# A change to a kernel

A Trainium2 kernel in raw Bass. Each change is traced through the code before it is run; then its result is given, and at the end why.

## The inputs

From the reference program:

~~~python
D_MODEL = 2048
BATCH = 1
SEQ = 256
DEPTH = 2
GRID_W = 64
CTX_LEN = 256
ROPE_THETA = 10000.0
Q_BLOCK = 128
LN_EPS = 1e-6
RMS_EPS = 1e-6
A_HEADS = 8
A_Q_LORA = 768
A_KV_LORA = 512
A_NOPE = 128
A_ROPE = 64
A_V = 128
A_SCALE = (A_NOPE + A_ROPE) ** -0.5
B_HEADS = 8
B_KV_HEADS = 2
B_GROUP = B_HEADS // B_KV_HEADS
B_HEAD_DIM = 128
B_SCALE = B_HEAD_DIM ** -0.5
A_WIDTH = A_HEADS * A_V
B_WIDTH = B_HEADS * B_HEAD_DIM
ATTN_WIDTH = A_WIDTH + B_WIDTH
ATTN_IN = A_Q_LORA + A_KV_LORA + A_ROPE + B_WIDTH + 2 * B_KV_HEADS * B_HEAD_DIM + ATTN_WIDTH
C_EXPAND = 2
C_WIDTH = C_EXPAND * D_MODEL
C_GROUPS = 16
C_GROUP_DIM = C_WIDTH // C_GROUPS
N_EVEN = (DEPTH + 1) // 2
N_ODD = DEPTH // 2
DEEPNORM_ALPHA = (2.0 * DEPTH) ** 0.25
DEEPNORM_BETA = (8.0 * DEPTH) ** -0.25
DEPTH_2 = 1
MIX_WIDTH = D_MODEL
HEAD_DIM = 128
DELTA_WIDTH = MIX_WIDTH // 2
N_DELTA_HEADS = DELTA_WIDTH // HEAD_DIM
DILATED_WIDTH = MIX_WIDTH - DELTA_WIDTH
N_BRANCH = 3
ATTN_BLOCK = 128
def setup_inputs(seed=0):
    out = dict(first_inputs(seed))
    for name, value in second_inputs(seed + 1).items():
        if name != "x":
            out[name + "_2"] = value
    return out
def setup_inputs(seed=0):
    import zlib
    import numpy as np
    out = dict(_drawn_inputs(seed))
    spreads = {}
    factors = {'ctx': 8.0,
     'c_ctx': 4.612,
     'ada_b': 8.0,
     'w_in_attn': 2.682,
     'wq_b': 8.0,
     'q_lora_norm': 8.0,
     'kv_lora_norm': 8.0,
     'wkv_b': 3.773,
     'q_norm_b': 8.0,
     'k_norm_b': 8.0,
     'norm_mix_w_2': 3.936,
     'delta_norm_w_2': 6.729,
     'norm_ffn_w_2': 11.956,
     'norm_final_w_2': 7.927}
    for name, (base, spread) in spreads.items():
        noise = np.random.default_rng([zlib.crc32(name.encode()), seed]).standard_normal(out[name].shape)
        drawn = base * np.exp(spread * noise) if base else spread * noise
        out[name] = __import__('jax').numpy.asarray(drawn.astype(out[name].dtype))
    for name, factor in factors.items():
        out[name] = (out[name] * factor).astype(out[name].dtype)
    return out
~~~

## The kernel

This version passes the check below. Parts that the changes do not touch are left out, as marked.

~~~python
from contextlib import ExitStack
import itertools
import math
import numpy as np
import concourse.bass as bass
from concourse import mybir
F32 = mybir.dt.float32
F32R = mybir.dt.float32r
I32 = mybir.dt.int32
ALU = mybir.AluOpType
ACT = mybir.ActivationFunctionType
AX = mybir.AxisListType
D = 2048
KT = 16
# ... lines 15 to 50 left out
def constants():
# ... lines 52 to 71 left out
    first = [("cosA", ca), ("sinA", sa), ("cosB", cb), ("sinB", sb), ("rot", rot)]
# ... lines 73 to 92 left out
    return {"base": blocks(base), "first": blocks(first), "fft": blocks(fft), "dil": blocks(dil), "delta": blocks(delta)}
# ... lines 94 to 98 left out
ENDS = (("oA", 3), ("oF", 1, 3), ("oM", 3), ("oX", 1, 3))
class Linear:
    def __init__(self, name, w, kts, segs, outs, split, rows=0, roll=0):
# ... lines 102 to 114 left out
        self.us = []
MIXER = [("qkv", 2), ("qkv", 3), ("z", 0), ("z", 1), ("qkv", 0), ("qkv", 1), ("qkv", 4), ("qkv", 5)]
# ... lines 117 to 119 left out
PAIR = (("fg", 0, 0), ("fg", 0, 1))
# ... lines 121 to 123 left out
ATT_FIRST = [(("oA", b), n) for b, n in FIRST]
OUT_FIRST = [(("oM", b), n) for b, n in FIRST]
def plan():
# ... lines 127 to 136 left out
    add("kpe", w, KT, [(1280, 64), (2624, 256)], [(64, T)] * 2 + full * 4)
    add("qb1", w, KT, [(1856, 512)], full * 4)
    add("kb", w, KT, [(2368, 256)], full * 4)
    for b in (2, 3, 0, 1):
        add(("gate", b), w, KT, [(2880 + 512 * b, 512)], full * 4)
    for p in range(4):
        add(("wq", p), ("wq_b", 0), 6, [(384 * p, 384)], [(128, T), (128, T), (64, T), (64, T)])
        add(("wkv", p), ("wkv_b", 0), 4, [(512 * p, 512)], [(128, 512)] * 2 + full * 4)
    for b in range(4):
        add(("oA", b), ("w_out_attn", 0), KT, [(512 * b, 512)], full * 4, roll=8)
    w = ("w_in_fourier", 0)
    for half in range(2):
        for b in range(4):
            add(("fg", half, b), w, KT, [(4096 + 2048 * half + 512 * b, 512)], full * 4)
        for b in range(4 * half, 4 * half + 4):
            add(("fu", b), w, KT, [(512 * b, 512)], [(128, 512)] * 2)
        for b in range(4):
            add(("oF", half, b), ("w_out_fourier", 0), KT, [(512 * b, 512)], full * 4, rows=2048 * half)
    w = ("w_in_2", 0)
    for hf in range(4):
        for x, base in (("q", 4128), ("k", 4128 + 3072), ("v", 4128 + 6144)):
            add(("d" + x, hf), w, KT, [(base + 1024 * br + 256 * hf, 256) for br in range(3)], full * 6)
    add("ab", w, KT, [(4096, 32)], [(32, T)])
    for name, b in MIXER:
        add((name, b), w, KT, [((3072 if name == "z" else 0) + 512 * b, 512)], full * 4)
    for b in range(4):
        add(("oM", b), ("w_out_2", 0), KT, [(512 * b, 512)], full * 4, roll=8)
    for half in range(2):
        for b in range(11 * half, 11 * half + 11):
            add(("ff", b), ("w_ffn_in_2", 0), KT, [(256 * b, 256), (5632 + 256 * b, 256)], full * 4)
        for b in range(4):
            add(("oX", half, b), ("w_ffn_out_2", 0), 22, [(512 * b, 512)], full * 4, rows=2816 * half)
    lin = {L.name: L for L in ls}
    head = []
    for q in range(4):
        head += [(("ada", b), n) for b in (q, 4 + q) for n in range(4)]
        for p in ((), (0,), (1,), (2, 3))[q]:
            head += [("cq", 2 * p), ("cq", 2 * p + 1), ("qb0", p)]
    head += [("ckv", n) for n in range(4)]
    begun = {name for name, _ in head}
    order = list(head)
    for L in ls:
        if L.name == PAIR[0]:
            order += [(name, n) for n in range(L.n) for name in PAIR]
        elif L.name in (ATT_FIRST[0][0], OUT_FIRST[0][0]):
            order += ATT_FIRST if L.name == ATT_FIRST[0][0] else OUT_FIRST
        elif L.name not in begun and L.name not in (PAIR[1], ATT_FIRST[2][0], OUT_FIRST[2][0]):
            order += [(L.name, n) for n in range(L.n)]
    units = []
    for name, n in order:
        L = lin[name]
        L.us.append(len(units))
        assert len(L.us) == n + 1
        units.append((L, L.cuts[n], L.cuts[n + 1]))
    assert all(len(L.us) == L.n for L in ls)
    return lin, units, head
LIN, UNITS, HEAD = plan()
OFFSETS = [0]
for _L, _a, _b in UNITS:
    OFFSETS.append(OFFSETS[-1] + 128 * (_b - _a) * _L.width)
LATER = [(0, b) for b in range(8, 12)] + [(1, b) for b in range(12)]
def pack_units(inputs):
    out = np.empty(OFFSETS[-1], np.float32)
    for u, (L, k0, k1) in enumerate(UNITS):
        w = np.asarray(inputs[L.w[0]])[L.w[1]]
        r0 = L.rows + 128 * ((k0 + L.roll) % L.kts)
        rows = np.concatenate([w[r0:r0 + 128 * (k1 - k0), c:c + n] for c, n in L.segs], axis=1)
        k = k1 - k0
        out[OFFSETS[u]:OFFSETS[u + 1]] = rows.reshape(k, 128, L.width).transpose(1, 0, 2).reshape(-1)
    return out
def pack_later(inputs):
    w = np.asarray(inputs["ada_w"])
    out = np.empty((len(LATER), 8, 128, 1024), np.float32)
    for n, (layer, blk) in enumerate(LATER):
        v = w[layer][:, 512 * blk:512 * blk + 512].reshape(8, 2, 128, 512)
        out[n] = v.transpose(0, 2, 1, 3).reshape(8, 128, 1024)
    return out
def pack_columns(inputs):
    return np.ascontiguousarray(np.concatenate(
        [np.asarray(inputs[src], np.float32).reshape(n, 128).T for _, src, n in COLUMNS], axis=1))
# ... lines 217 to 229 stand in the diff
                ends.setdefault(u + 2, []).append(n // 8)
            n += 1
            if n == 96:
                credit = 0.0
                break
    assert n == 128 and min(u for u, ns in steps.items() if 96 in ns) >= fg
    return steps, ends
LATER_STEPS, LATER_ENDS = plan_later()
RAW_OF = [u % 6 if u < len(HEAD) - 4 else u % SLOTS for u in range(len(UNITS))]
HIGH_OF = [u % 4 if u < len(HEAD) - 4 else u % HIGH for u in range(len(UNITS))]
def before(of):
    last, out = {}, []
    for u, b in enumerate(of):
        out.append(last.get(b))
        last[b] = u
    return out
RAW_BEFORE, HIGH_BEFORE = before(RAW_OF), before(HIGH_OF)
MOMENT_SLOT = {2: 2, 3: 3, 6: 0, 7: 1}
NORM_SLOT = {5: 2, 6: 3, 10: 0, 11: 1}
TURN_SLOT = {6: (2, 0), 7: (2, 2), 8: (3, 0), 9: (3, 2), 12: (0, 0), 13: (0, 2), 14: (1, 0), 15: (1, 2)}
COPY_SLOT = {s + 1: name[1] for s, (name, n) in enumerate(HEAD) if name[0] == "ada" and n == 3}
ADA_SLOT = {s + (blk != 7): blk for s, blk in COPY_SLOT.items()}
LAST_BLOCK = dict(zip((4, 1, 5, 2, 6, 3, 7), (0, 4, 1, 5, 2, 6, 3)))
H_SLOT = {12: 0, 18: 1, 29: 2, 39: 3}
CTX_SLOT = {20: 0, 23: 1, 32: 2, 40: 3}
class Tally:
    def __init__(self, handle):
        self.handle, self.held, self.value = handle, {}, {}
    def restart(self):
        self.held = {}
    def up(self, sem, *names, by=1):
        self.held[sem] = self.held.get(sem, 0) + by
        for n in names:
            self.value[n] = (sem, self.held[sem])
        return self.handle(sem), by
    def now(self, sem):
        return self.handle(sem), self.held.get(sem, 0)
class Banks:
    def __init__(self):
        self.where = {}
        self.restart()
    def restart(self):
        self.turn, self.holds = {}, {}
    def claim(self, ring, name):
        i = self.turn.get(ring, 0)
        self.turn[ring] = i + 1
        b = ring[i % len(ring)]
        before = self.holds.get(b)
        self.holds[b] = name
        self.where[name] = b
        return b, before
GROUPS = [(0, 1), (1, 1)] + [(i, 2) for i in range(2, 16, 2)]
NORM_AHEAD = {"n1": (("fg", 0, 0), [3, 5, 6, 8]), "n2": (("dq", 0), [2, 4, 6, 8]), "n3": (("ff", 0), [2, 5])}
LINS = (0, 1, 2, 3, 4)
SIDE = (5, 6, 7)
ALLB = (0, 1, 2, 3, 4, 5, 6, 7)
OUTB = (4, 5, 6, 7)
TAIL = (0, 1, 2, 3)
class Blank:
    def then_inc(self, sem, n):
        return self
    def wait_ge(self, sem, n):
        return self
    def dma_start(self, *a, **k):
        return self
    def matmul(self, *a, **k):
        return self
    def transpose(self, *a, **k):
        return self
    def copy(self, *a, **k):
        return self
    def mul(self, *a, **k):
        return self
    def activation(self, *a, **k):
        return self
    def tensor_copy(self, *a, **k):
        return self
    def tensor_tensor(self, *a, **k):
        return self
    def tensor_scalar(self, *a, **k):
        return self
    def scalar_tensor_tensor(self, *a, **k):
        return self
    def tensor_reduce(self, *a, **k):
        return self
    def reciprocal(self, *a, **k):
        return self
    def memset(self, *a, **k):
        return self
# ... lines 319 to 326 left out
def under(first, rates, second):
    for n in rates:
        run_on(first, n)
        run_on(second)
        yield
def program(nc, a, out, cmaps):
    with ExitStack() as ctx:
# ... lines 334 to 368 left out
        class Region:
            def __init__(self, base, size):
                self.base, self.size, self.at = base, size, 0
            def place(self, *dims):
# ... lines 373 to 375 left out
                assert self.at <= self.size, (self.at, self.size)
# ... lines 377 to 379 left out
            def const(self, name):
                cols, width = cmaps[name]
                v = self.take(width)
                named = {k: v[:, c:c + n] for k, (c, n) in cols.items()}
# ... lines 384 to 405 left out
        assert K.at <= end
# ... lines 407 to 435 left out
        fc = R.const("first")
# ... lines 437 to 446 left out
        assert R.at <= R.size - UNIT
# ... lines 448 to 468 left out
        assert R.at <= R.size - UNIT
# ... lines 470 to 479 left out
        assert R.at <= mix_at + 8 * T
# ... lines 481 to 538 left out
        def first_unit(name):
            return LIN[name].us[0]
# ... lines 541 to 554 left out
        def pe_unit(e, name, n, held, operands, ready=None):
            L = LIN[name]
            u, k0, k1 = L.us[n], L.cuts[n], L.cuts[n + 1]
            e.wait_ge(*at("lo", u) if L.split else at("landed", u))
            sets = [(q, x) for q, members in enumerate(L.groups) for x in range(len(members))]
            steps = [(kt, q, x) for kt in range(k0, k1) for q, x in sets]
            by_output = n == L.n - 1 and name in ENDS
            if by_output:
# ... lines 563 to 565 left out
                steps = [(kt, q, x) for q, x in sets for kt in range(k0, k1)]
            for kt, q, x in steps:
# ... lines 568 to 574 left out
                first, last = kt == 0 and x == 0, kt == L.kts - 1
                if L.split:
                    hi = unit_cut(high[HIGH_OF[u]][1], u)[:, kt - k0, :]
                    lo = unit_cut(raw[RAW_OF[u]][1], u)[:, kt - k0, :]
                    mm(e, o, *operands(kt, i, hi, 0), first, False)
                    mm(e, o, *operands(kt, i, hi, 1), False, False)
                    ins = mm(e, o, *operands(kt, i, lo, 0), False, last)
                else:
                    w = unit_cut(raw[RAW_OF[u]][0], u)[:, kt - k0, :]
                    ins = mm(e, o, *operands(kt, i, w), first, last)
                names = [("ps", "lin", name, q)] if last and x == len(L.groups[q]) - 1 else []
                if (kt, q, x) == steps[-1]:
# ... lines 587 to 589 left out
            for blk in LATER_ENDS.get(u, []):
                pe_later_end(e, blk, u)
        def pe_linear(e, name, operands, ready=None, side=None, rate=1):
            held = {}
            for n in range(LIN[name].n):
                pe_unit(e, name, n, held, operands, ready)
                run_on(side, rate[n] if isinstance(rate, list) else rate)
        def pe_pair(e, names, operands, ready):
            held = ({}, {})
            for n in range(LIN[names[0]].n):
                for x, name in enumerate(names):
                    pe_unit(e, name, n, held[x], operands, ready)
        def pe_later_end(e, n, u):
            o = claim(e, SIDE if u < LIN[("oA", 0)].us[0] else SIDE[0:2], "later", n)
# ... lines 604 to 618 left out
        def pe_ada_unit(e, blk, n, held):
            u = LIN[("ada", blk)].us[n]
# ... lines 621 to 682 left out
        def pe_qk(e):
# ... lines 684 to 686 left out
            e.wait_ge(*at("const first"))
# ... lines 688 to 750 left out
        def pe_sums(e, name, b, tmps, Z):
            for q in (2 * b, 2 * b + 1):
# ... lines 753 to 758 left out
                for j in range(2):
                    i = 2 * q + j
                    for t in range(2):
                        first, last = i + t == 0, i == KT - 1
                        if Z is not None:
                            e.wait_ge(*at(name, "in", i))
                            mm(e, o[:, 8 * t:8 * t + 4], X[:, i, t * 128:(t + 1) * 128], Z["cx"][:, i, :], first, last)
                            ins = mm(e, o[:, 8 * t + 4:8 * t + 6], tmps[q % 2][:, j * T + t * 128:j * T + (t + 1) * 128], Z["cq"][:, i, :],
                                     False, last)
                        else:
                            ins = mm(e, o[:, 8 * t:8 * t + 1], tmps[q % 2][:, j * T + t * 128:j * T + (t + 1) * 128], mean[:, 0:1], first, last)
# ... lines 770 to 969 left out
        def pe_level_6(e, dr, n):
            U4 = mats(UU, dr, n)
            o = claim(e, ALLB, "last", dr, n)
# ... lines 973 to 980 left out
            ins.then_inc(*up("pe_delta", ("ps", "last", dr, n)))
# ... lines 982 to 1083 left out
        def tensor_program(e):
# ... lines 1085 to 1106 left out
            for p in range(4):
                pe_linear(e, ("wq", p), of_cq, lambda kt: [("c split", 0)] if p == 0 and kt == 0 else [], attention, WQ_RATE[p])
                pe_linear(e, ("wkv", p), of_ckv, lambda kt: [("c split", 1)] if p == 0 and kt == 0 else [], attention, WKV_RATE[p])
                e.wait_ge(*at("out", "lin", ("wq", p), 1))
# ... lines 1111 to 1113 left out
            held = {("oA", 0): {}, ("oA", 1): {}}
# ... lines 1115 to 1123 left out
            for b in (2, 3):
                pe_linear(e, ("oA", b), of_y, None, side, [3 - b, 0, 1, 1])
# ... lines 1126 to 1131 left out
            for half in range(2):
                for b in range(0 if half else 2, 4):
                    pe_linear(e, ("fg", half, b), of_H, None, side)
# ... lines 1135 to 1198 left out
        def act_pair(e, names):
            for n in range(LIN[names[0]].n):
                for name in names:
                    act_hi(e, LIN[name].us[n] + 2)
        def act_units(e, name, side=None, rate=1, upto=len(UNITS)):
            L = LIN[name]
            for n in range(L.n):
                if L.split:
                    act_hi(e, min(L.us[n] + 2, upto))
# ... lines 1208 to 1239 left out
        def act_more_loads(e):
            act_const(e, "first", fc)
# ... lines 1242 to 1246 left out
        def act_head_side(e, s):
# ... lines 1248 to 1260 left out
            if s == LIN["ckv"].us[0] - 1:
                for q in range(3):
                    act_out(e, "cq", q, cq[:, 2 * q:2 * q + 2, :], pair)
            if s == LIN["ckv"].us[0]:
# ... lines 1265 to 1332 left out
        def act_attention(e):
            for i in range(NATT + 4):
                if i < NATT:
                    scale = A_SCALE if att[i][0] < 8 else B_SCALE
                    if i == 0:
                        e.wait_ge(*at("used", LIN["kb"].us[1]))
# ... lines 1339 to 1404 left out
        def act_ahead(e, name, g):
            f, steps = NORM_AHEAD[name]
            if g in steps:
                act_hi(e, first_unit(f) + 2 + steps.index(g))
# ... lines 1409 to 1537 left out
        def act_y(e, l, dr):
            for n in range(4):
# ... lines 1540 to 1543 left out
                elif dr == 1:
                    e.wait_ge(*at("ps", "last", 0, n))
# ... lines 1546 to 1555 left out
        def act_delta(e, conv):
            e.wait_ge(*at("used", LIN[MIXER[-1]].us[3]))
# ... lines 1558 to 1581 left out
            first = first_unit(("oM", 0))
            act_hi(e, first)
# ... lines 1584 to 1588 left out
            act_hi(e, first + 1)
# ... lines 1590 to 1592 left out
            act_hi(e, first + 2)
            act_head_root(e, "osum", 2, 1.0 / 128)
            act_hi(e, first + 4)
# ... lines 1596 to 1600 left out
        def act_ffn(e, b):
# ... lines 1602 to 1609 left out
            if half == 1 and b == 11:
                e.wait_ge(*at("used", LIN[("oX", 0, 3)].us[5]))
            e.copy(acthi[:, i:i + 2, :], act[:, i:i + 2, :]).then_inc(*up("act_ffn", ("act hi", b)))
            yield
        def scalar_program(e):
# ... lines 1615 to 1649 left out
            for p in range(4):
                act_units(e, ("wq", p), attention, WQ_RATE[p])
                act_out(e, ("wq", p), 0, qn[:, 2 * p:2 * p + 2, :], pair)
                act_out(e, ("wq", p), 1, qp[0:64, 2 * p:2 * p + 2, :], lambda b: two(b[0:64, :]))
# ... lines 1654 to 1661 left out
            e.wait_ge(*at("used", LIN[("wkv", 3)].us[0]))
            e.dma_start(X[:, :, :], a["x_turned"].rearrange("p (a b) -> p a b", a=KT)).then_inc(*up("x_turned", ("x turned",), by=16))
            for x, (name, n) in enumerate(ATT_FIRST):
                act_hi(e, LIN[name].us[n] + 2)
# ... lines 1666 to 1676 left out
            for b in (2, 3):
                act_units(e, ("oA", b), side, [3 - b, 1, 1, 0])
# ... lines 1679 to 1685 left out
            for half in range(2):
                for b in range(4):
                    if half or b > 1:
                        act_units(e, ("fg", half, b), act_sines(e) if half == 0 and b == 2 else side)
                    run_on(side, 99)
                    side = None
                    for q in range(2):
                        i = 4 * b + 2 * q
                        if half == 1 and b + q == 0:
                            e.wait_ge(*at("used", LIN[("oF", 0, 3)].us[3]))
                        e.wait_ge(*at("ps", "lin", ("fg", half, b), q))
                        e.activation(fy[:, i:i + 2, :], pair(ps("lin", ("fg", half, b), q)), ACT.Silu).then_inc(
                            *up("act_out", ("out", "lin", ("fg", half, b), q)))
# ... lines 1699 to 1723 left out
                act_units(e, ("dk", hf), itertools.chain(act_none(3), pairs), [1, 1, 1, 1, 1, 0, 0, 1])
                for br in range(3):
                    act_out(e, ("dk", hf), br, dk[f][:, 2 * br:2 * br + 2, :], pair)
                act_units(e, ("dv", hf), itertools.chain(act_none(3), pairs), [1, 1, 1, 1, 1, 0, 0, 0])
                run_on(pairs, 99)
                for br in range(3):
                    act_out(e, ("dv", hf), br, dv[f][:, br, :, :], pair)
                pairs = act_dilated(e, hf)
            act_units(e, "ab", pairs)
            act_out(e, "ab", 0, abT, lambda b: b[0:32, 0:T])
            conv = act_conv(e)
            side = under(pairs, [1] * 32, under(conv, [0] + CONV_RATE, act_delta_ahead(e)))
            n = 0
            for name, b in MIXER:
                act_units(e, (name, b), side, upto=first_unit(("oM", 0)) - 1)
                for q in range(2):
                    if name == "z":
                        i = 4 * b + 2 * q
                        e.wait_ge(*at("ps", "lin", ("z", b), q))
                        e.activation(z[:, i:i + 2, :], pair(ps("lin", ("z", b), q)), ACT.Silu).then_inc(
                            *up("act_out", ("out", "lin", ("z", b), q)))
                        continue
                    if n >= 4:
                        e.wait_ge(*at("conv", TILES[2 * (n - 4) + 1]))
                    if b == 4 and q == 0:
                        e.wait_ge(*at("ps", "hrs", "dlk"))
                    e.wait_ge(*at("ps", "lin", ("qkv", b), q))
                    for x in range(2):
                        t = 4 * b + 2 * q + x
                        e.mul(qkv[:, t, :], ps("lin", ("qkv", b), q)[:, x * T:x * T + T], V("conv", 48 + t)).then_inc(*up("act_out"))
                    act_out(e, ("qkv", b), q, cstage[:, n % 4, :], whole)
                    n += 1
            act_delta(e, conv)
            side = act_squares_of(e, "n3", 0, tmpX)
            for name, n in OUT_FIRST:
                act_hi(e, LIN[name].us[n] + 2)
            run_on(side)
            side = itertools.chain(side, act_squares_of(e, "n3", 1, tmpX))
            for b in (2, 3):
                act_units(e, ("oM", b), side, [3 - b, 1, 1, 0])
                side = act_squares_of(e, "n3", b, tmpX)
            run_on(side, 99)
            act_root_of_sums(e, "n3")
            for g in range(len(GROUPS)):
                e.wait_ge(*at("n3", "h", g))
                act_h_high(e, "h3", g)
                act_ahead(e, "n3", g)
            side = None
            for half in range(2):
                for b in range(11 * half, 11 * half + 11):
                    act_units(e, ("ff", b), side)
                    for q in range(2):
                        n = 2 * b + q
                        if n >= 4:
                            e.wait_ge(*at("fconv", n - 4, 1))
                        act_out(e, ("ff", b), q, cst[n % 4][:, :], whole)
                    side = act_ffn(e, b)
                for b in range(4):
                    act_units(e, ("oX", half, b), side, [1, 1, 1, 1, 1, 1] if b == 0 else [0, 1, 1, 1, 0, 1])
                    side = None
                    if half == 1:
                        side = itertools.chain(act_squares_of(e, "n4", b, tmpX), act_weighed(e, b) if b < 3 else ())
            for _ in range(2):
                run_on(side)
                act_weigh(e, 3, (12, 13) if _ == 0 else (14, 15))
            act_root_of_sums(e, "n4")
            e.wait_ge(*at("result scale"))
            for b in (3, 0, 1, 2):
                o = osb[4 + b]
                if b == 3:
                    e.wait_ge(*at("ps", "fT", 1, 3))
                e.mul(o, ps("fT", 1, 3)[:, :] if b == 3 else o, sm[:, 25:26]).then_inc(*up("act_norm", ("stored row", 4 + b)))
            for b in (3, 0, 1, 2):
                e.wait_ge(*at("stored row", 4 + b))
                e.dma_start(out[0, 128:256, b * 512:(b + 1) * 512], osb[4 + b]).then_inc(*up("out_dma_act", ("out stored", 1), by=16))
            e.wait_ge(*at("out stored", 1))
        def dve_lo(e, upto):
            for u in range(ahead_dve[0], min(upto + 1, len(UNITS))):
                if UNITS[u][0].split:
                    e.wait_ge(*at("hi", u))
# ... lines 1804 to 1813 stand in the diff
                for name in names:
                    dve_lo(e, LIN[name].us[n] + 2)
                    dve_after(e, LIN[name].us[n])
        def dve_units(e, name, side=None, rate=1, upto=len(UNITS)):
            L = LIN[name]
# ... lines 1819 to 1826 stand in the diff
            for kt in range(2):
                w, s = own[:, n % 2, kt, :], cv[:, 2 * (n % 8) + kt, 0:1]
                if n % 8 + kt == 0:
                    e.wait_ge(*(at("ps", "later", n // 8 - 2) if n >= 16 else at("cv")))
                    ins = e.tensor_scalar(o, w, s, None, ALU.mult)
                else:
                    e.wait_ge(*now("dve_ada"))
                    ins = e.scalar_tensor_tensor(o, w, s, o, ALU.mult, ALU.add)
                ins.then_inc(*up("dve_ada", ("later summed", n)))
        def dve_mod_end(e, layer, blk, n, src, *names):
            bias = V("ada_b", 48 * layer + 4 * blk, 4).unsqueeze(2).to_broadcast([128, 4, n])
            m = mod[layer][:, 4 * blk:4 * blk + 4, 0:n]
            e.tensor_tensor(m, src[:, 0:4 * n].rearrange("p (m n) -> p m n", n=n), bias, ALU.add).then_inc(
                *up("dve_mod", ("mod", layer, blk), *names))
            if 4 <= blk < 8:
                e.wait_ge(*now("dve_mod"))
                e.tensor_scalar(m, m, 1.0, None, ALU.add).then_inc(*up("dve_mod", ("mod", layer, blk)))
        def dve_later_end(e, n):
            e.wait_ge(*at("ps", "later", n))
            dve_mod_end(e, *LATER[n], 1, ps("later", n), ("out", "later", n))
        def dve_moments(e, tt):
            e.wait_ge(*at("x landed", tt))
            for g in range(4):
                e.bn_stats(st[:, tt, g, :], srcs[tt][:, g * 512:(g + 1) * 512]).then_inc(*up("dve_head"))
            e.wait_ge(*now("dve_head"))
            e.bn_aggr(mv[:, tt, :], st[:, tt, :, :]).then_inc(*up("dve_head", ("moments", tt)))
        def dve_scale(e, tt):
            e.wait_ge(*at("deviation", tt))
            e.reciprocal(rs[:, tt, :], rs[:, tt, :]).then_inc(*up("dve_head"))
            e.wait_ge(*now("dve_head"))
            e.scalar_tensor_tensor(nb[:, tt, :], mv[:, tt, 0:1], -1.0, rs[:, tt, :], ALU.mult, ALU.mult).then_inc(
                *up("dve_head", ("scale", tt)))
        def dve_head(e):
            e.wait_ge(*at("cv hi"))
            e.tensor_tensor(cvr[:, :, 2:4], cv, cvr[:, :, 0:2].bitcast(F32), ALU.subtract).then_inc(*up("dve_head", ("cv split",)))
            for s, (name, n) in enumerate(HEAD):
                late = s >= 38
                if not late:
                    dve_lo(e, s + (3 if s < 44 else 2))
                if s in MOMENT_SLOT:
                    dve_moments(e, MOMENT_SLOT[s])
                if s - 2 in MOMENT_SLOT:
                    dve_scale(e, MOMENT_SLOT[s - 2])
                if s in ADA_SLOT:
                    blk = ADA_SLOT[s]
                    e.wait_ge(*at("columns"))
                    e.wait_ge(*at("ps", "adaT", blk))
                    dve_mod_end(e, 0, blk, 2, ps("adaT", blk), ("out", "adaT", blk))
                if s - 1 in H_SLOT:
                    dve_h(e, H_SLOT[s - 1])
                if s in CTX_SLOT:
                    dve_hc_modulate(e, CTX_SLOT[s])
                if s - 2 in CTX_SLOT:
                    dve_hc(e, CTX_SLOT[s - 2])
                if late:
                    dve_lo(e, s + (3 if s < 44 else 2))
                dve_after(e, s)
        def dve_h(e, q):
            e.wait_ge(*at("h hi", q))
            v = slice(4 * q, 4 * q + 4)
            e.tensor_tensor(HLr[:, v, :], HL[:, v, :], HLhi[:, v, :].bitcast(F32), ALU.subtract).then_inc(*up("dve_h", ("h", q)))
        def dve_hc_modulate(e, q):
            e.wait_ge(*at("out", "xh", 1, 3))
            e.wait_ge(*now("dve_mod"))
            for x in range(4 * q, 4 * q + 4):
                v = HC[:, x, :]
                e.tensor_scalar(v, v, mod[0][:, 16 + x, 1:2], mod[0][:, x, 1:2], ALU.mult, ALU.add).then_inc(
                    *up("dve_h", ("ctx modulated", q)))
        def dve_hc(e, q):
            e.wait_ge(*at("hc hi", q))
            v = slice(4 * q, 4 * q + 4)
            e.tensor_tensor(HCr[:, v, :], HC[:, v, :], HChi[:, v, :].bitcast(F32), ALU.subtract).then_inc(*up("dve_h", ("hc", q)))
        def dve_rms_cols(e, name, tiles, n, gain):
            for _ in range(len(tiles) // 2):
                yield
            e.wait_ge(*at("out", "rms", name))
            e.reciprocal(sqA[:, 0:n], sqA[:, 0:n]).then_inc(*up("dve_norm"))
            yield
            e.wait_ge(*now("dve_norm"))
            for i, v in enumerate(tiles):
# ... lines 1907 to 1918 left out
        def dve_rope(e, name, m, n, v, cos, sin):
# ... lines 1920 to 1923 left out
            e.wait_ge(*at("const first"))
# ... lines 1925 to 1982 left out
        def dve_out(e, name, layer, col0, into):
            L = LIN[name]
# ... lines 1985 to 2025 left out
        def dve_norm(e, name, Z, h, layer):
# ... lines 2027 to 2081 left out
            last = len(GROUPS)
            for g in range(1, last + 2):
                if g < last:
                    dve_scaled(e, name, g)
                if g - 1 < last:
# ... lines 2087 to 2131 left out
        def dve_ahead(e, name, g):
            f, steps = NORM_AHEAD[name]
            if g in steps:
                dve_lo(e, first_unit(f) + 2 + steps.index(g))
        def dve_fourier(e, blk):
            half = blk // 4
            yield
            for gi in range(3):
# ... lines 2140 to 2144 left out
                if gi < 2:
# ... lines 2146 to 2151 left out
                    e.wait_ge(*at("out", "lin", ("fg", half, blk % 4), gi))
# ... lines 2153 to 2184 left out
        def dve_halves(e, x, hf):
            for br in range(3):
# ... lines 2187 to 2192 left out
                e.tensor_tensor(two(rt[n % 2][0:32, :]), two(ps("half", x, hf, br)[0:32, :]),
                                sin2.unsqueeze(1).to_broadcast([32, 2, T]), ALU.mult).then_inc(
                    *up("dve_dil", ("out", "half", x, hf, br), ("sin part", n)))
# ... lines 2196 to 2317 left out
        def dve_turned_back(e):
            e.wait_ge(*at("solved"))
            e.wait_ge(*at("used", LIN[MIXER[-1]].us[3]))
# ... lines 2321 to 2338 left out
        def dve_level_6(e, dr):
            for n in range(4):
                o = ps("last", dr, n)
                v = mats(VV, 1, n)[:, :, 0:64] if dr else mats(UU, 0, n)[0:64, :, 64:128]
                e.wait_ge(*at("ps", "last", dr, n))
                e.tensor_tensor(v, v, v4(o[:, 0:256] if dr else o[0:64, 0:256]), ALU.subtract).then_inc(
                    *up("dve_delta", ("out", "last", dr, n), ("inverse", dr, n)))
# ... lines 2346 to 2371 left out
        def dve_delta(e, conv):
# ... lines 2373 to 2398 left out
                e.tensor_tensor(v4(rhs[1][:, n, :]), vv, c4(bt[:, c, 8 + 4 * hf:12 + 4 * hf]), ALU.mult).then_inc(
                    *up("dve_delta", *([("rhs", 1, n)] if n < 2 else [])))
            for n in (0, 1):
                dve_new_v(e, n)
            for dr in range(2):
                for n in (2, 3):
                    dve_rhs(e, dr, n)
            for n in (2, 3):
                dve_new_v(e, n)
            first = first_unit(("oM", 0))
            dve_lo(e, first)
            dve_mix_low(e, (4, 5, 6, 7))
            dve_lo(e, first + 2)
            dve_head_rstd(e, "osum", 2)
            dve_lo(e, first + 3)
            for p in range(4):
                dve_apply(e, "osum", p, osum[:, 2 * p:2 * p + 2, :], V("dn"))
            for p in range(4):
                v = osum[:, 2 * p:2 * p + 2, :]
                e.wait_ge(*at("applied", "osum", p))
                e.wait_ge(*at("out", "lin", ("z", p // 2), p % 2))
                e.tensor_tensor(v, v, z[:, 2 * p:2 * p + 2, :], ALU.mult).then_inc(*up("dve_delta", ("mixed z", p)))
            dve_lo(e, first + 4)
            dve_mix_low(e, (0, 1, 2, 3))
        def dve_mix_low(e, qs_):
            for q in qs_:
                e.wait_ge(*at("mix hi", q))
                e.tensor_tensor(mixlo[:, 2 * q:2 * q + 2, :], mixed[:, 2 * q:2 * q + 2, :], Hhi[:, 2 * q:2 * q + 2, :].bitcast(F32),
                                ALU.subtract).then_inc(*up("dve_delta", ("mix split", q)))
        def dve_ffn(e, b):
            i, half = 2 * (b % 11), b // 11
            for x in range(2):
                n = 2 * b + x
                e.wait_ge(*at("out", "lin", ("ff", b), x))
                for j in range(2):
                    f = 44 * x + 2 * b + j
                    dve_taps(e, cvt[n % 4][:, j * T:(j + 1) * T], cst[n % 4][:, j * T:(j + 1) * T], lambda y: V("fconv", 88 * y + f), 3,
                             "dve_conv", ("fconv", n, j))
                yield
            v = act[:, i:i + 2, :]
            if b == 11:
                e.wait_ge(*at("used", LIN[("oX", 0, 3)].us[5]))
            e.wait_ge(*at("fsilu", b))
            e.wait_ge(*at("fconv", 2 * b + 1, 1))
            e.tensor_tensor(v, two(cvt[(2 * b) % 4][:, :]), two(cvt[(2 * b + 1) % 4][:, :]), ALU.mult).then_inc(*up("dve_ffn", ("fact", b)))
            yield
            e.wait_ge(*at("act hi", b))
            e.tensor_tensor(actlo[:, i:i + 2, :], v, acthi[:, i:i + 2, :].bitcast(F32), ALU.subtract).then_inc(
                *up("dve_ffn", ("act split", half, b % 11)))
            yield
        def vector_program(e):
            ahead_dve[0] = 0
            nhalf[0] = 0
            dve_head(e)
            side = dve_norms_first(e)
            dve_units(e, "kpe", side, 2)
            dve_units(e, "qb1", side, 2)
            run_on(side, 99)
            side = dve_qk(e)
            dve_units(e, "kb")
            dve_units(e, ("gate", 2), side, 3)
            dve_units(e, ("gate", 3), side, 3)
            run_on(side, 99)
            attention = dve_attention(e)
            dve_units(e, ("gate", 0), attention, 2)
            dve_units(e, ("gate", 1), attention, 2)
            for p in range(4):
                dve_units(e, ("wq", p), attention, WQ_RATE[p])
                dve_units(e, ("wkv", p), attention, WKV_RATE[p])
                if p == 2:
                    e.wait_ge(*at("ps", "tv", 15))
                if p == 3:
                    dve_y_low(e, (4, 5, 6, 7, 0, 1))
                for i in range(2):
                    e.wait_ge(*at("used", LIN[("gate", 1)].us[3]))
                    e.wait_ge(*at("ps", "lin", ("wkv", p), 2 + i))
                    e.tensor_copy(va_[p // 2][:, 2 * i:2 * i + 2, 256 * (p % 2):256 * (p % 2) + 256],
                                  two(ps("lin", ("wkv", p), 2 + i)[:, :])).then_inc(
                        *up("dve_out", ("out", "lin", ("wkv", p), 2 + i), ("va", p)))
                dve_rope(e, ("qp", p), 64, 512, qp[0:64, 2 * p:2 * p + 2, :].rearrange("p a b -> p (a b)"),
# ... lines 2479 to 2487 stand in the diff
                    dve_factors(e, "n1", 0, n1)
                if x in (5, 7):
                    dve_out(e, name, 0, 32, ("n1", "in"))
                if x == 5:
                    dve_totals(e, "n1", n1)
            for b in (2, 3):
                dve_units(e, ("oA", b))
                dve_out(e, ("oA", b), 0, 32, ("n1", "in"))
            dve_norm(e, "n1", n1, "h1", 0)
            e.tensor_scalar(X[:, :, :], X[:, :, :], ALPHA, None, ALU.mult).then_inc(*up("dve_out"))
            dve_pair(e, PAIR)
            side = None
            for half in range(2):
                for b in range(4):
                    if half or b > 1:
                        dve_units(e, ("fg", half, b), dve_angles(e) if half == 0 and b == 2 else side)
                    run_on(side, 99)
                    side = None
                for b in range(4 * half, 4 * half + 4):
                    dve_units(e, ("fu", b), side)
                    run_on(side, 99)
                    side = dve_fourier(e, b)
                for b in range(4):
                    dve_units(e, ("oF", half, b), side)
                    run_on(side, 99)
                    side = None
                    dve_out(e, ("oF", half, b), 1, 32, ("n2", "in") if half else ("x half",))
                    if half == 1 and b == 0:
                        dve_totals(e, "n2", n2)
                if half == 0:
                    dve_factors(e, "n2", 1, n2)
            dve_norm(e, "n2", n2, "h2", 1)
            pairs = iter(())
            for hf in range(4):
                dve_units(e, ("dq", hf), pairs, [1, 0, 0, 1, 0, 0, 1, 0])
                dve_units(e, ("dk", hf), itertools.chain(dve_halves(e, "q", hf), pairs), [1, 1, 1, 1, 1, 0, 0, 1])
                dve_units(e, ("dv", hf), itertools.chain(dve_halves(e, "k", hf), pairs), [1, 1, 1, 1, 1, 0, 0, 0])
                run_on(pairs, 99)
                pairs = dve_dilated(e, hf)
            dve_units(e, "ab", pairs)
            conv = dve_conv(e)
            side = under(pairs, [1] * 32, under(conv, CONV_RATE, dve_delta_ahead(e)))
            for name in MIXER:
                dve_units(e, name, side, upto=first_unit(("oM", 0)) - 1)
            dve_delta(e, conv)
            for x, (name, n) in enumerate(OUT_FIRST):
                dve_lo(e, LIN[name].us[n] + 2)
                if x in (5, 7):
                    dve_out(e, name, None, 0, ("n3", "in"))
            for b in (2, 3):
                dve_units(e, ("oM", b))
                dve_out(e, ("oM", b), None, 0, ("n3", "in"))
            dve_rms_rows(e, "n3", n3, "h3")
            side = None
            for half in range(2):
                for b in range(11 * half, 11 * half + 11):
                    dve_units(e, ("ff", b), side)
                    side = dve_ffn(e, b)
                for b in range(4):
                    dve_units(e, ("oX", half, b), side, [1, 1, 1, 1, 1, 1])
                    side = None
                    dve_out(e, ("oX", half, b), None, 0, ("n4", "in") if half else ("x3",))
            dve_rms_rows(e, "n4", None, None)
            e.wait_ge(*now("dve_norm"))
            for b in (3, 0, 1, 2):
                o = osb[b]
                if b == 3:
                    e.wait_ge(*at("ps", "fT", 0, 3))
                e.wait_ge(*at("out", "fT", 0, 2))
                e.tensor_scalar(o, ps("fT", 0, 3)[:, :] if b == 3 else o, sm[:, 24:25], None, ALU.mult).then_inc(
                    *up("dve_norm", ("stored row", b)))
        def gpsimd_program(e):
            for n in range(128):
                if n > 1:
                    e.wait_ge(*at("later summed", n - 2))
                else:
                    e.wait_ge(*at("used", max(u for u in range(len(HEAD) - 4) if RAW_OF[u] == 5)))
                e.dma_start(own[:, n % 2, :, :], a["later"][n // 8, n % 8].rearrange("p (k c) -> p k c", k=2)).then_inc(
                    *up(f"own_half{n % 2}", ("own landed", n), by=16))
            n = 0
            for hf in range(4):
                for x, buf in (("q", dq), ("k", dk)):
                    for br in range(3):
# ... lines 2571 to 2575 left out
                        e.wait_ge(*at("sin part", n))
# ... lines 2577 to 2583 left out
            us = LIN[MIXER[-1]].us
            e.wait_ge(*at("used", us[2]))
            e.memset(VV[:, 0:24, :], 0.0).then_inc(*up("pool_delta", ("zero",)))
            e.wait_ge(*at("used", us[3]))
# ... lines 2588 to 2623 left out
def kernel(**inputs):
# ... lines 2625 to 2633 left out
    for name, (cols, v) in constants().items():
        arrays["const_" + name] = v
        cmaps[name] = (cols, v.shape[1])
    aps = {name: nc.dram_tensor("in_" + name, v.shape, mybir.dt.from_np(v.dtype), kind="ExternalInput").ap()
           for name, v in arrays.items()}
    out = nc.dram_tensor("out_0", (1, 256, 2048), F32, kind="ExternalOutput").ap()
    program(nc, aps, out, cmaps)
    r = run_bass_kernel_spmd(nc, [{"in_" + name: v for name, v in arrays.items()}], core_ids=[0])
    return r.results[0]["out_0"]
~~~

## The check

Each version is built for the chip and then run in the instruction-level simulator with its race detector on. The run must end, and the outputs must be finite and agree with the reference within bounds. A version can fail by a data race, a semaphore race, a deadlock, NaN or inf, wrong values, a read of memory that it has not written, or a refusal by the build. The simulator fills memory that was never written with NaN and refuses most reads of bytes that still belong to an earlier tile.

## Change 1, to the kernel above

~~~diff
--- before.py
+++ after.py
@@ -217,13 +217,13 @@
 def plan_later():
     steps, ends = {}, {}
     first, n = LIN["ckv"].us[0], 0
-    wq, oA, last, fg = LIN[("wq", 0)].us[0], LIN[("oA", 0)].us[0], LIN[("oA", 2)].us[3], LIN[("fg", 0, 2)].us[0]
+    last, fg = LIN[("oA", 2)].us[3], LIN[("fg", 0, 2)].us[0]
     credit = 0.0
     for u in range(first, len(UNITS)):
         if n == 128 or last < u < fg or (n == 96 and u < fg):
             continue
-        credit += 2.0 if u < first + 13 else 1.5 if u < wq else 2.5 if u < oA else 1.5 if u < fg else 1.0
-        while n < 128 and credit >= 1:
+        credit += 96 / (last + 1 - first) if u < fg else 1.0
+        while n < 128 and credit > 0.999:
             credit -= 1
             steps.setdefault(u, []).append(n)
             if n % 8 == 7:
@@ -1804,10 +1804,10 @@
                     e.tensor_tensor(unit_view(raw[RAW_OF[u]][1], u), unit_view(raw[RAW_OF[u]][0], u),
                                     unit_view(high[HIGH_OF[u]][1], u).bitcast(F32), ALU.subtract).then_inc(*up("w_lo", ("lo", u)))
             ahead_dve[0] = max(ahead_dve[0], upto + 1)
-        def dve_after(e, u):
-            for n in LATER_STEPS.get(u, []):
+        def dve_after(e, u, part=None):
+            for n in LATER_STEPS.get(u, [])[0 if part != 1 else 1:1 if part == 0 else None]:
                 dve_later(e, n)
-            for blk in LATER_ENDS.get(u, []):
+            for blk in LATER_ENDS.get(u, []) if part != 1 else []:
                 dve_later_end(e, blk)
         def dve_pair(e, names):
             for n in range(LIN[names[0]].n):
@@ -1819,8 +1819,9 @@
             for n in range(L.n):
                 if L.split:
                     dve_lo(e, min(L.us[n] + 2, upto))
-                dve_after(e, L.us[n])
+                dve_after(e, L.us[n], 0)
                 run_on(side, rate[n] if isinstance(rate, list) else rate)
+                dve_after(e, L.us[n], 1)
         def dve_later(e, n):
             o = acc[(n // 8) % 2]
             e.wait_ge(*at("own landed", n))
@@ -2479,9 +2480,10 @@
                          fc["cosA"][0:64, :], fc["sinA"][0:64, :])
             for x, (name, n) in enumerate(ATT_FIRST):
                 dve_lo(e, LIN[name].us[n] + 2)
-                dve_after(e, LIN[name].us[n])
+                dve_after(e, LIN[name].us[n], 0)
                 if x < 4:
                     run_on(attention, 2 if x < 3 else 99)
+                dve_after(e, LIN[name].us[n], 1)
                 if x == 3:
                     dve_y_low(e, (2, 3))
                     e.wait_ge(*at("X in"))
~~~

### Trace

1. The diff in order.
 - `plan_later`: removes `wq` and `oA`. It replaces the piecewise credit with `96 / (last + 1 - first)` below `fg` and 1.0 above, and the threshold becomes `credit > 0.999`. This moves the units at which steps 0..95 and the block ends run.
 - `dve_after`: gains `part`, which slices the step list (0: first step; 1: the rest; None: all) and runs ends unless `part == 1`.
 - `dve_units`: part 0 before `run_on(side…)`, part 1 after it.
 - `vector_program`, ATT_FIRST loop: the same split around `run_on(attention…)`.
 - Touched: `own` halves, `acc[0..1]`, `mod[layer]`, semaphores `dve_ada` and `dve_mod`, and banks of `SIDE` (5,6,7) or `SIDE[0:2]` (5,6) for "later". No new buffer and no new instruction.

2. Unit numbers, relative to `first = LIN["ckv"].us[0]`. The printed rates and `us` indices, with 2048 columns per unit, give ckv 4, kpe 3, qb1 4 and kb 2 (13 in all, matching the old `first + 13`). Then come four gates of 4 (to 29), four wq/wkv pairs of 2+1 (to 41), ATT_FIRST 8 (41..48), oA2 49..52 and oA3 53..56. So `last = first+52`, N = 53, and the credit is 96/53 = 1.8113 per unit. The cutting code is left out; these counts come from its users.

3. Does the assert `n == 128 and … 96 in ns … >= fg` still hold? After k units the cumulative credit is 96k/53. It is an integer only at k = 53, and otherwise at least 1/53 from one, so 0.999 changes nothing midway. At k = 53 rounding could leave 0.99999…, which exceeds 0.999, so step 95 falls on `last`. Then `n == 96` sets credit 0 and breaks. `last < u < fg` is skipped, and from `fg` on 1.0 > 0.999 gives one step per unit, 32 units, exactly as before. The assert holds for any N.

4. First, middle and last trips.
 - u=0: credit 1.81, step 0. u=1: 2.62, steps 1 and 2. At most two steps fall on a unit, since the carry is below 1.
 - u=44: cumulative goes from 79.70 to 81.51, steps 79 and 80.
 - u=52: ends with step 95.
 - Block ends (`u + 2`): 6, 10, 15, 19, 24, 28, 32, 37, 41, 46, 50, 54.
 - The old rates put the last ends at 42, 48 and 53.

5. Does slicing lose or repeat a step? `[0 if part != 1 else 1:1 if part == 0 else None]` is [0:1] for part 0, [1:None] for part 1 and [0:None] for None. Ends run once, in part 0 or None. The head and `dve_pair` use None. Step order stays 0,1,2,…, which matches gpsimd's `wait_ge(*at("later summed", n - 2))` and the alternating `own[:, n % 2…]`. A half is refilled only after its consumer, and `own_half{n % 2}` keeps one semaphore per half; the Trainium skill's DMA page advises one per in-flight slot.

6. Is an accumulator overwritten before PE reads it? Step 8b waits `at("ps", "later", n // 8 - 2)`. Block 2 starts at u=8 (cumulative 14.49 to 16.30) and needs block 0, which ended at unit 6. Block 11 starts at u=48 and needs block 9, which ended at 46. Both ends are earlier on PE, and the wait enforces the hazard; the DVE chain uses `now("dve_ada")` for every dependent add.

7. Who reads `mod`, and is it written by then? LATER blocks 0..3 (layer 0, blocks 8..11) end by 19, long before `dve_out(e, name, 0, 32, …)` at ATT_FIRST x=5 (u=46). Blocks 4..11 (layer 1, blocks 0..7) now end at 54, inside `dve_units(e, ("oA", 3))`. The call `dve_norm(e, "n1", n1, "h1", 0)` comes after that, so the bytes are written first in DVE order.

8. Question: `dve_factors(e, "n1", 0, n1)` runs at x=3, u=44, while block 9 moved from end 42 to end 46. Could it read layer 1, blk 5? The body is left out. In the old version blocks 10 and 11 ended at 48 and 53, also after x=3, so a full layer-1 scale range was not available there either. Blocks 0..8 remain done by 41. A read of blk 5 alone, out of the 4..7 scale group, has no support in the printed lines.

9. Can moving the second step past the side stall the engines? Suppose step 8j+7 sits in part 1 at unit u. PE takes it in `pe_later_end` after its unit u+2, having issued its sides through u+1. DVE's side at u would have to need PE work issued after that point. Already, `dve_lo` for u+3 comes at DVE's iteration u+1, after side u, and PE's unit u+3 waits `at("lo", u)`. The permitted lag shrinks by one unit and does not vanish. Example: step 71 is the second step of u=39 (wq 3, second unit), after its attention trip; PE needs it after u=41. DVE's trip uses `WQ_RATE[3]`, the name PE's `pe_linear` uses for the same unit, so the trips are aligned and no two-unit lead is visible.

10. The `run_on(attention, … 99)` at x=3 (u=44): step 79 is first and goes before it; step 80 goes after it. Block 9's last step therefore does not even depend on the 99 run. Step 87 comes at u=48 and step 95 at u=52, where no side remains on DVE.

11. Bank claims. Ends 41, 46, 50 and 54 use the ring `SIDE[0:2]`, starting with 5. The end at 41 is new at x=0, while attention still runs, and DVE waits `ps later 8` before its attention trip. If the holder of bank 5 were released only by that trip, the two would lock. The attention claims and the body of `pe_later_end` are left out. The old end at 42 had the same shape one unit later. Earlier ends shift the `SIDE` ring among attention tiles too. `claim` returns `before`, the prior holder, for an ordering wait, so aliasing would show up as a stall, not a race; the printed lines show no such stall.

12. Ends 50 and 54: DVE issued `dve_out` of oA0 and oA1 (x=5, x=7) before 50 and of oA2 before 54. PE's rates `[3 - b, 0, 1, 1]` put at most one side trip before each. The previous "later" holder of each bank was drained at an earlier end.

13. Weighing. The plan arithmetic, slicing, accumulators and `mod` reads all close. The riskiest new access is block 11's sum, finished at `last` and written to `mod` at oA3's second unit. `dve_later_end`'s `wait_ge(*at("ps", "later", n))`, followed by the later `dve_norm`, closes it. What stays open is a slot cycle between the end at 41 and attention in unseen lines, which would be a deadlock. The forecast is a pass.

Verdict before the run: it passes the check (chance of passing: 75 in 100).

### Result

The version passed the check. It also gave the right result on a Trainium2 chip.

## Why change 1 passed

A near version deadlocked:

~~~text
DeadlockException: Deadlock detected!
simulate(): machine quiescent with 12 timeline(s) still parked — deadlock:
  Core 0: ACT waits for DVE, DVE waits for ACT.
  Core 0: ACT is stuck at I-24613 (Activation, kernel.py:1401): dve_mod (Sem136) is 20 and must be >= 22. DVE I-28512 (TensorTensor, kernel.py:1839) would add 1, but comes 110 instructions after I-28312, where DVE is stuck; 11 more instructions would add to it.
  Core 0: DVE is stuck at I-28312 (TensorTensor, kernel.py:2116): act_norm (Sem120) is 41 and must be >= 43. ACT I-24613 (Activation, kernel.py:1401) would add 1, but ACT is stuck at it; 156 more instructions would add to it.
[cut]
~~~

From that version to this one (the hunks that bear on the fault; 3 others are left out):

~~~diff
--- before.py
+++ after.py
@@ -221,8 +221,8 @@
     credit = 0.0
     for u in range(first, len(UNITS)):
-        if n == 128 or last < u < fg or (n == 64 and u < fg):
+        if n == 128 or last < u < fg or (n == 96 and u < fg):
             continue
-        credit += 2.0 if u < first + 13 else 1.0
-        while n < 128 and credit >= 1:
+        credit += 96 / (last + 1 - first) if u < fg else 1.0
+        while n < 128 and credit > 0.999:
             credit -= 1
             steps.setdefault(u, []).append(n)
@@ -230,8 +230,8 @@
                 ends.setdefault(u + 2, []).append(n // 8)
             n += 1
-            if n == 64:
+            if n == 96:
                 credit = 0.0
                 break
-    assert n == 128 and min(u for u, ns in steps.items() if 64 in ns) >= fg
+    assert n == 128 and min(u for u, ns in steps.items() if 96 in ns) >= fg
     return steps, ends
 LATER_STEPS, LATER_ENDS = plan_later()
~~~

The place most likely to break is the deadline for the late blocks. `LATER` indices 8 to 11 are layer 1, blocks 4 to 7, and their sums must be in `mod` before DVE waits for the ACT work that reads them; the message shows this for index 8.

The near version stopped at `n == 64`, so only indices 0 to 7 finished before `fg`. Its message fits `dve_mod_end` exactly. Eight head blocks give 4 + 4·2 = 12 increments and eight later blocks give 8, so `dve_mod` stands at 20. Block (1, 4) has two increments, so 22 is its completed value. From 20 to the end 12 increments remain, which is the printed one plus 11. ACT waited for that block. DVE was stuck earlier, likely in `dve_norm(e, "n1", n1, "h1", 0)`, waiting for `act_norm`, and its own step for the block came 110 instructions later. The two lines lie in omitted code.

Here `n == 96` and `96 / (last + 1 - first)` spread all 96 steps over 53 units. `credit > 0.999` keeps step 95 on `last` despite rounding. The last end falls on `last + 2`, the second unit of `("oA", 3)`, which DVE issues before `dve_norm`. The deciding rule, in-order issue with waits, comes from the code and the message. A slip of step 95 past `last` would pass the assert (not run).

The trace in hindsight. The forecast was right. Step 7 decided it: block ends finish at 54, before `dve_norm`. It checked the order on DVE only and did not mention ACT's wait on `dve_mod`, which the message reveals.

Step 6 is false twice. "Block 2 starts at u=8": after nine units the credit is 16.30, so u=8 holds steps 14 and 15, and step 16 comes at u=9. "Block 11 starts at u=48": u=48 holds steps 86 and 87, and step 88 comes at u=49. Its conclusion stands. Step 12's "at most one side trip before each" holds only within one pass: for b = 2 the rates are 1, 0, 1, 1, so up to three trips come before the end at 54.

Steps 8, 11 and 12 rested on left-out lines: the body of `dve_factors`, the attention claims, the ring's other users. For these inputs, the result settles step 8's doubt about `mod` and step 11's about a slot cycle.

To carry over. When background work is respread over the units of a two-engine program, work out at which unit the last piece lands, and check that it comes, on its own engine, before that engine waits for another engine that needs the piece.
